# A change to a kernel

A Trainium2 kernel in raw Bass. Each change is traced through the code before it is run; then its result is given, and at the end why.

## The inputs

From the reference program:

~~~python
D_MODEL = 2048
BATCH = 1
SEQ = 128
DEPTH = 1
DEC_BATCH = 1
DEC_SEQ = 512
PAST_LEN = 128
GRID_W = 64
N_HEADS = 12
HEAD_DIM = 128
D_ATTN = N_HEADS * HEAD_DIM
D_SSM = 512
SSM_GROUP = 16
N_GROUPS = D_SSM // SSM_GROUP
STATE_DIM = 64
D_MIX = D_ATTN + D_SSM
D_IN = 3 * D_ATTN + D_SSM
WIN_H = 8
WIN_W = 16
Q_COL_BLOCK = 16
K_COL_BLOCK = 32
N_COL_BLOCKS = GRID_W // Q_COL_BLOCK
CTX_Q_BLOCK = 128
N_EXPERTS = 16
EXPERT_FF = 1024
CAPACITY_FACTOR = 2
EPS = 1e-6
NEG_INF = -1e30
kernel_name = "hymba_natten_s5_ec_diffusion_step"
~~~

The reference program's inputs, by name, type and shape:

~~~text
x_prompt: float32 [1, 128, 2048]
x_sample: float32 [1, 512, 2048]
cache_k: float32 [1, 1, 128, 12, 128]
cache_v: float32 [1, 1, 128, 12, 128]
state_ssm_re: float32 [1, 1, 2, 32, 64]
state_ssm_im: float32 [1, 1, 2, 32, 64]
c: float32 [1, 2048]
c_ctx: float32 [2048]
w_ada: float32 [1, 2048, 12288]
b_ada: float32 [1, 12288]
norm1_g: float32 [1, 2048]
norm2_g: float32 [1, 2048]
w_in: float32 [1, 2048, 5120]
q_norm_g: float32 [1, 128]
k_norm_g: float32 [1, 128]
rel_pos_bias: float32 [1, 12, 15, 31]
ssm_a_re: float32 [1, 2, 32, 64]
ssm_a_im: float32 [1, 2, 32, 64]
ssm_log_dt: float32 [1, 2, 32]
ssm_b_re: float32 [1, 2, 32, 64, 16]
ssm_b_im: float32 [1, 2, 32, 64, 16]
ssm_c_re: float32 [1, 2, 32, 16, 64]
ssm_c_im: float32 [1, 2, 32, 16, 64]
ssm_d: float32 [1, 512]
w_glu: float32 [1, 512, 512]
b_glu: float32 [1, 512]
w_out: float32 [1, 2048, 2048]
w_router: float32 [1, 2048, 16]
w_expert_gate: float32 [1, 16, 2048, 1024]
w_expert_up: float32 [1, 16, 2048, 1024]
w_expert_down: float32 [1, 16, 1024, 2048]
~~~

## The kernel

This version passes the check below. Parts that the changes do not touch are left out, as marked.

~~~python
from contextlib import ExitStack, contextmanager
import math
import numpy as np
import concourse.bass as bass
from concourse import mybir
F32 = mybir.dt.float32
U32 = mybir.dt.uint32
ALU = mybir.AluOpType
ACT = mybir.ActivationFunctionType
AX = mybir.AxisListType.X
P = 128
D = 2048
KT = D // P
N_CTX = 128
N_LAT = 512
TOK = N_CTX + N_LAT
TT = TOK // P
GRID_W = 64
ROWS = N_LAT // GRID_W
HEADS = 12
HD = 128
D_ATTN = HEADS * HD
D_SSM = 512
STATE = 64
SSM_C = 16
MIX_T = (D_ATTN + D_SSM) // P
CHUNKS_M = D_SSM // P
QS = 4
EXPERTS = 16
FF = 1024
CAP_L = 2 * N_LAT // EXPERTS
CAP_C = 2 * N_CTX // EXPERTS
SLOTS = CAP_L + CAP_C
EPS = 1e-6
NEG = -1e30
RPB_W = 31
RPB_H = 15
SPAN = 7 * RPB_W + 32 + 16
RPB_PAD = 16
SEG = 32
NSEG = N_LAT // SEG
BANK = 512
ADA_N = 6 * D // BANK
KEY_START = [0, 64, 192, 256]
VARIANT = [0, 1, 1, 2]
BIAS_OFF = [16, 8, 0]
START = 12
class Chain:
    def __init__(self, eng, sem):
        self.eng, self.sem, self.base, self.k = eng, sem, 0, 0
    def mark(self, ins):
        ins.then_inc(self.sem, 1)
        self.k += 1
    def wait(self):
        self.eng.wait_ge(self.sem, self.base + self.k)
    def link(self, ins):
        self.mark(ins)
        self.wait()
    @contextmanager
    def body(self, i, per):
        start, self.base, self.k = self.base + self.k, self.base + self.k + i * per, 0
        yield
        assert self.k == per, (self.k, per)
        self.base, self.k = start, 0
    def passed(self, n):
        self.base = self.base + n
def trunk_step(nc, t, out):
    ctx = ExitStack()
    with ctx:
        def sb(name, shape, dt=F32):
            return ctx.enter_context(nc.sbuf_tensor(name, shape, dt))
        free = []
        def sem(name):
            return ctx.enter_context(nc.semaphore(name))
        def free_sem(name, start=START):
            s = sem(name)
            free.append((s, start))
            return s
        def apart(eng):
            eng.sem_inc(s_steps, 1)
        mod_d = nc.dram_tensor("mod_rows", (2, 6 * D), F32, kind="Internal").ap()
        h2_d = nc.dram_tensor("h2_rows", (TOK, D), F32, kind="Internal").ap()
        PS = ctx.enter_context(nc.psum_tensor("PS", [P, 8 * BANK], F32))
        def bank(b, n=BANK, at=0):
            return PS[:, b * BANK + at:b * BANK + at + n]
        consts = sb("consts", [P, 352])
        ident, ones = consts[:, 0:128], consts[:, 128:256]
# ... lines 88 to 90 left out
        mixT_ = sb("mixT_", [P, MIX_T * TOK])
# ... lines 92 to 99 left out
        cTv = cT[:, :].rearrange("p (c k) -> p c k", c=2)
# ... lines 101 to 107 left out
        used = [0]
        def at(start):
            used[0] = start
        def take(n, parts=P):
            a = used[0]
            used[0] += n
            assert used[0] <= 31880, used[0]
            return work[0:parts, a:a + n]
# ... lines 116 to 118 left out
        BT = take(2048).rearrange("p (m d c l) -> p m (d c l)", m=4, d=2, c=2)
        CT = take(3072).rearrange("p (m d c l) -> p m d c l", m=4, d=2, c=3)
# ... lines 121 to 130 left out
        cexp = take(2048).rearrange("p (c n) -> p c n", c=2)
        x_in = mixT_[:, 0:D]
        x_n = mixT_[:, D:2 * D]
        bexp = mixT_[:, 4096:4096 + 2048].rearrange("p (c n) -> p c n", c=2)
        bbar = mixT_[:, 6144:6144 + 2048].rearrange("p (c n) -> p c n", c=2)
        bscr = mixT_[:, 8192:8192 + 2048].rearrange("p (c n) -> p c n", c=2)
        at(after_tables)
        w_u = take(2048).rearrange("p (k n) -> p k n", k=KT)
        uT = take(2 * TOK).rearrange("p (d t) -> p d t", d=2)
        BTm = take(512).rearrange("p (d c l) -> p d c l", d=2, c=2)
        CTm = take(768).rearrange("p (d c l) -> p d c l", d=2, c=3)
        E2m = take(512).rearrange("p (c d q s) -> p c d q s", c=2, d=2, q=4)
        E1m = take(256).rearrange("p (c d q s) -> p c d q s", c=2, d=2, q=4)
        lanem = take(24).rearrange("p (n d q) -> p n d q", n=3, d=2)
        finm = take(16).rearrange("p (c d q) -> p c d q", c=2, d=2)
        rot = [take(2 * TOK).rearrange("p (c t) -> p c t", c=2) for _ in range(3)]
        rot_tmp = take(2 * N_LAT).rearrange("p (c t) -> p c t", c=2)
        prod = [take(4 * TOK).rearrange("p (c t) -> p c t", c=4) for _ in range(2)]
        rin = take(2 * TOK).rearrange("p (c t) -> p c t", c=2)
        gsc = take(2 * TOK).rearrange("p (c t) -> p c t", c=2)
        back = mixT_[:, 4 * TOK:8 * TOK].rearrange("p (c t) -> p c t", c=4)
        y_u = mixT_[:, 8 * TOK:9 * TOK]
        w_glu = take(2048).rearrange("p (k n) -> p k n", k=4)
        sig_u = [take(TOK) for _ in range(2)]
        fin_rows = [take(128, 32) for _ in range(2)]
        at(0)
        w_qkv = [take(6144).rearrange("p (k c n) -> p k c n", k=KT, c=3) for _ in range(2)]
        spans = take(HEADS * SPAN).rearrange("p (h s) -> p h s", h=HEADS)
        span = take(SPAN)
        biasm = [take(768).rearrange("p (v n) -> p v n", v=3) for _ in range(2)]
        qT = [take(TOK) for _ in range(2)]
        kT = [take(TOK) for _ in range(2)]
        vS = [take(TOK).rearrange("p (t n) -> p t n", t=TT) for _ in range(2)]
        sq = [take(TOK) for _ in range(2)]
        rstd = take(TOK)
        kc_in = [take(128) for _ in range(2)]
        kcT = [take(128) for _ in range(2)]
# ... lines 168 to 171 left out
        probsT_half = take(2 * P)
        at(0)
        w_out_ring = [take(8192).rearrange("p (k n) -> p k n", k=MIX_T) for _ in range(2)]
        x1 = hT_[:, :].rearrange("p (t d) -> p t d", t=TT)
        scale2 = take(2 * D).rearrange("p (c n) -> p c n", c=2)
        shift2 = take(2 * D).rearrange("p (c n) -> p c n", c=2)
        norm2 = take(D)
        w_r = take(256).rearrange("p (k e) -> p k e", k=KT)
        aff = take(TT * 16).rearrange("p (t e) -> p t e", t=TT)
        stat = take(40).rearrange("p (t n) -> p t n", t=TT)
# ... lines 182 to 196 left out
        RING = 3
# ... lines 198 to 223 left out
        s_ada_mm = free_sem("s_ada_mm")
        s_mod = free_sem("s_mod")
        s_modout = [free_sem(f"s_modout{i}", 16) for i in range(2)]
        s_modrow = sem("s_modrow")
        s_modT = sem("s_modT")
        s_mods = sem("s_mods")
        s_hlat = sem("s_hlat")
        s_hctx = sem("s_hctx")
        s_rows = sem("s_rows")
        s_ract = sem("s_ract")
        s_rdve = sem("s_rdve")
        s_lane = sem("s_lane")
        s_tab = sem("s_tab")
        s_bbar = sem("s_bbar")
        s_bct = sem("s_bct")
        s_bcev = sem("s_bcev")
        s_wu = sem("s_wu")
        s_u = free_sem("s_u")
        s_uev = free_sem("s_uev")
        s_urev = sem("s_urev")
        s_smcopy = sem("s_smcopy")
        s_bu = sem("s_bu")
        s_rmul = free_sem("s_rmul")
        s_rot = sem("s_rot")
        s_radd = sem("s_radd")
        s_scan = free_sem("s_scan")
        s_back = free_sem("s_back")
        s_backp = free_sem("s_backp")
        s_y = free_sem("s_y")
        s_yu = free_sem("s_yu")
        s_g = free_sem("s_g")
        s_finT = sem("s_finT")
        s_finout = sem("s_finout")
        s_wglu = sem("s_wglu")
        s_glu = sem("s_glu")
        s_sig = sem("s_sig")
# ... lines 260 to 292 left out
        s_n2rows = sem("s_n2rows")
        s_ss2 = free_sem("s_ss2")
        s_h2 = sem("s_h2")
        s_x1out = sem("s_x1out")
        s_h2out = [sem(f"s_h2out{i}") for i in range(2)]
        s_h2T = sem("s_h2T")
        s_h2Tev = sem("s_h2Tev")
        s_logit = sem("s_logit")
        s_nmx = sem("s_nmx")
        s_eaff = sem("s_eaff")
        s_aff = sem("s_aff")
        s_affT = sem("s_affT")
        s_affev = sem("s_affev")
        s_top = sem("s_top")
        s_topT = sem("s_topT")
        s_slot = sem("s_slot")
        s_gate2 = sem("s_gate2")
        s_w = [sem(f"s_w{i}") for i in range(RING)]
        s_row = sem("s_row")
        s_gath = [sem(f"s_gath{i}") for i in range(2)]
        s_xsT = sem("s_xsT")
        s_xsev = sem("s_xsev")
        s_gu = free_sem("s_gu")
        s_sg = sem("s_sg")
        s_hh = free_sem("s_hh")
        s_hhT = free_sem("s_hhT")
        s_hhev = sem("s_hhev")
        s_dn = free_sem("s_dn")
        s_ye = free_sem("s_ye")
        s_scat = sem("s_scat")
        s_added = free_sem("s_added")
        s_cload = sem("s_cload")
        s_xss = sem("s_xss")
        s_finm = free_sem("s_finm")
        s_fin = sem("s_fin")
        s_epool = sem("s_epool")
        s_dve = sem("s_dve")
        s_pool = sem("s_pool")
        s_x1sq = sem("s_x1sq")
        s_biased = sem("s_biased")
        s_rsum = sem("s_rsum")
        s_rstd = sem("s_rstd")
        s_h2m = sem("s_h2m")
        y_out, new_k, new_v, st_re, st_im = (out[n] for n in ("y", "new_k", "new_v", "st_re", "st_im"))
        w_in_v = t["w_in"].rearrange("(k p) n -> p k n", p=P)
        w_ada_v = t["w_ada"].rearrange("(k p) n -> p k n", p=P)
        w_out_v = t["w_out"].rearrange("(k p) n -> p k n", p=P)
        w_gate_v = t["w_gate"].rearrange("e (k p) n -> p e k n", p=P)
        w_up_v = t["w_up"].rearrange("e (k p) n -> p e k n", p=P)
        w_down_v = t["w_down"].rearrange("e (k p) n -> p e k n", p=P)
        def windows(a):
            if a == 4:
                return [(64, TT - 1, 0, P)]
            first = KEY_START[a]
            if first % P == 0:
                local = [(64, first // P, 0, P), (64 + P, first // P + 1, 0, P)]
            else:
                return [(0, first // P, 64, P), (P, first // P + 1, 0, P), (64 + 256, None, 0, P),
                        (2 * P, first // P + 2, 0, 64)]
            return local + [(64 + 256, None, 0, P)]
        def min_heads(n):
            return min(n, HEADS) if isinstance(n, int) else n
        def heads_in_turn(eng, step):
            step(0, 0, 0, None)
            with eng.Fori(0, HEADS // 2 - 1) as i:
                step(2 * i + 1, 1, i, 2 * i)
                step(2 * i + 2, 0, i + 1, 2 * i + 1)
            step(HEADS - 1, 1, HEADS // 2 - 1, HEADS - 2)
            step(None, 0, None, HEADS - 1)
        block = ctx.enter_context(nc.Block())
        @block.sync
        def _(sp):
            for s, n in free:
                sp.sem_inc(s, n)
            sp.dma_start(consts[:, :], t["consts"]).then_inc(s_const, 16)
            with sp.Fori(0, TT) as i:
                sp.wait_ge(s_xn, START + i)
                apart(sp)
                sp.dma_start(x_in, t["x"][bass.ds(i * P, P), :]).then_inc(s_x, 16)
            with sp.Fori(0, ADA_N // 2) as i:
                for s in range(2):
                    n = 2 * i + s
                    sp.wait_ge(s_ada_mm, START + n - 1)
                    apart(sp)
                    sp.wait_ge(s_mod, START + n - 1)
                    apart(sp)
                    sp.dma_start(w_ada_ring[s], w_ada_v[:, :, bass.ds(n * BANK, BANK)]).then_inc(s_ada[s], 16)
                    sp.dma_start(b_ada_ring[s], t["b_ada"][:, bass.ds(n * BANK, BANK)].to_broadcast([2, BANK]))\
                        .then_inc(s_ada[s], 16)
            for s in range(2):
                sp.wait_ge(s_modout[s], 16 + 16 * (ADA_N // 2))
            for c in range(2):
                sp.dma_start(modrow[c * 32:(c + 1) * 32, :], mod_d[c, 0:2 * D].rearrange("(r n) -> r n", n=P))\
                    .then_inc(s_modrow, 16)
            sp.wait_ge(s_bct, 8)
            sp.wait_ge(s_modT, 1)
            sp.dma_start(w_glu, t["w_glu"].rearrange("(k p) n -> p k n", p=P)).then_inc(s_wglu, 16)
            with sp.Fori(0, CHUNKS_M) as m:
                sp.wait_ge(s_u, START + m)
                apart(sp)
                sp.dma_start(w_u, w_in_v[:, :, bass.ds(m * P + 3 * D_ATTN, P)]).then_inc(s_wu, 16)
            sp.wait_ge(s_mixu, 4)
            sp.wait_ge(s_finout, 32)
            for qc in range(16):
                src = bass.AP(t["rpb"].tensor, qc, [[RPB_W, 8], [RPB_W * RPB_H, HEADS], [1, SPAN]])
                sp.dma_start(spans[qc * 8:(qc + 1) * 8, :, :], src).then_inc(s_span, 16)
            with sp.Fori(0, HEADS // 2) as i:
                for s in range(2):
                    h = 2 * i + s
                    sp.wait_ge(s_vmm, START + 2 * h - 2)
                    apart(sp)
                    for j in range(3):
                        sp.dma_start(w_qkv[s][:, :, j, :], w_in_v[:, :, bass.ds(h * P + j * D_ATTN, P)])\
                            .then_inc(s_wqkv[s], 16)
                    sp.wait_ge(s_kcT, START + h - 1)
                    apart(sp)
                    sp.wait_ge(s_pv, START + 5 * h - 5)
                    apart(sp)
                    sp.dma_start(kc_in[s], t["cache_k"][:, bass.ds(h * P, P)]).then_inc(s_cache[s], 16)
                    sp.dma_start(vc[s], t["cache_v"][:, bass.ds(h * P, P)]).then_inc(s_cache[s], 16)
            sp.wait_ge(s_pv, START + 5 * HEADS)
            sp.wait_ge(s_o, START + 5 * HEADS)
            for s in range(2):
                sp.wait_ge(s_kvout[s], 32 + 32 * (HEADS // 2))
            sp.dma_start(x1, t["x"].rearrange("(t p) d -> p t d", p=P)).then_inc(s_xre, 16)
            with sp.Fori(0, 2) as i:
                for s in range(2):
                    n = 2 * i + s
                    sp.wait_ge(s_omm, START + 5 * n - 5)
                    apart(sp)
                    sp.dma_start(w_out_ring[s], w_out_v[:, :, bass.ds(n * BANK, BANK)]).then_inc(s_wout[s], 16)
                    sp.wait_ge(s_x1, START + 5 * n - 5)
                    apart(sp)
                    for c in range(2):
                        sp.dma_start(gate1[s][:, c, :],
# ... lines 428 to 438 left out
            with sp.Fori(0, EXPERTS) as e:
                for j in range(6):
# ... lines 441 to 449 left out
                    else:
                        src = w_down_v[:, bass.ds(e, 1), :, (j - 4) * 1024:(j - 3) * 1024]
                        dst = w_ring[j % RING].rearrange("p (k n) -> p k n", k=8)
                    sp.dma_start(dst, src.rearrange("p e k n -> p (e k) n")).then_inc(s_w[j % RING], 16)
            sp.wait_ge(s_scat, 16 * EXPERTS)
        @block.scalar
        def _(act):
# ... lines 457 to 460 left out
            for dst, name in ((r_are, "a_re"), (r_aim, "a_im"), (r_h0r, "h0_re"), (r_h0i, "h0_im")):
                act.dma_start(dst, t[name]).then_inc(s_rows, 16)
            act.wait_ge(s_bzero, 2)
            for c, name in enumerate(("b_re", "b_im")):
# ... lines 465 to 484 left out
            act.activation(r_tmp[7], r_tmp[5], ACT.Sin).then_inc(s_ract, 1)
            with act.Fori(0, TT) as i:
                act.wait_ge(s_x, 16 * (i + 1))
                act.wait_ge(s_xt, START + 4 * i)
                act.activation(x_n, x_in, ACT.Square, accum_out=small[:, 0:1]).then_inc(s_xsum, 1)
                act.wait_ge(s_xsum, i + 1)
                act.wait_ge(s_eps, 1)
                act.activation(small[:, 1:2], small[:, 0:1], ACT.Sqrt, bias=eps[:, :], scale=1 / D).then_inc(s_xss, 1)
                for b in range(4):
                    act.wait_ge(s_xt, START + 4 * i + b + 1)
                    act.activation(hT[:, 4 * b:4 * b + 4, bass.ds(i * P, P)], bank(4 + b).rearrange("p (k t) -> p k t", k=4),
                                   ACT.Copy).then_inc(s_xev, 1)
            with act.Fori(0, ADA_N // 2) as i:
                for s in range(2):
                    act.wait_ge(s_mod, START + 2 * i + s + 1)
                    act.dma_start(mod_d[:, bass.ds((2 * i + s) * BANK, BANK)], mod_ring[s]).then_inc(s_modout[s], 16)
            for n in range(4):
                act.wait_ge(s_bct, n + 1)
                c, d = n // 2, n % 2
                dst = BT.rearrange("p m (d c l) -> p d c m l", d=2, c=2)[:, d, c]
                act.activation(dst, bank(4 + n).rearrange("p (m l) -> p m l", m=4), ACT.Copy).then_inc(s_bcev, 1)
            for n in range(4):
                act.wait_ge(s_bct, 4 + n + 1)
                c, d = n // 2, n % 2
                src = bank(n).rearrange("p (m l) -> p m l", m=4)
                if c == 0:
                    act.activation(CT[:, :, d, 0, :], src, ACT.Copy)
                act.activation(CT[:, :, d, c + 1, :], src, ACT.Copy, scale=-1.0).then_inc(s_bcev, 1)
            act.wait_ge(s_bcev, 8)
            act.wait_ge(s_mods, 1)
            act.wait_ge(s_xev, START + 4 * TT)
            for k in range(KT):
                act.activation(hT[:, k, N_LAT:TOK], hT[:, k, N_LAT:TOK], ACT.Identity, bias=shift1[:, k:k + 1],
                               scale=scale1[:, k:k + 1]).then_inc(s_hctx, 1)
            act.wait_ge(s_tab, 1)
            with act.Fori(0, CHUNKS_M) as m:
                act.wait_ge(s_y, START + 8 * m)
                act.wait_ge(s_back, START + 8 * m)
                act.wait_ge(s_backp, START + 8 * m)
                act.wait_ge(s_finm, START + 8 * m)
                one = [(BTm.rearrange("p d c l -> p (d c l)"), BT[:, bass.ds(m, 1), :].rearrange("p m l -> p (m l)")),
                       (CTm.rearrange("p d c l -> p (d c l)"),
                        CT.rearrange("p m d c l -> p m (d c l)")[:, bass.ds(m, 1), :].rearrange("p m l -> p (m l)"))]
                for dst, src in ((E2m, E2), (E1m, E1)):
                    src = src.rearrange("p c (d m q) s -> p (c d) m (q s)", d=2, m=4)[:, :, bass.ds(m, 1), :]
                    one.append((dst.rearrange("p c d q s -> p (c d) (q s)"), src.rearrange("p a m n -> p a (m n)")))
                for n, which in enumerate((0, 5, 6)):
                    src = lanev[:, which, :].rearrange("p (d m q) -> p d m q", d=2, m=4)[:, :, bass.ds(m, 1), :]
                    one.append((lanem[:, n], src.rearrange("p d m q -> p d (m q)")))
                for dst, src in one:
                    act.activation(dst, src, ACT.Copy).then_inc(s_smcopy, 1)
                act.wait_ge(s_u, START + m + 1)
                act.wait_ge(s_yu, START + m)
                act.activation(uT[:, 0, 0:N_LAT].rearrange("p (r c) -> p r c", r=ROWS),
                               bank(6).rearrange("p (c r) -> p r c", r=ROWS), ACT.Copy).then_inc(s_uev, 1)
                act.activation(uT[:, 0, N_LAT:TOK], bank(7, N_CTX), ACT.Copy).then_inc(s_uev, 1)
                act.wait_ge(s_yu, START + m + 1)
                act.activation(gT[:, bass.ds(m, 1), :].rearrange("p m t -> p (m t)"), y_u, ACT.Gelu_apprx_tanh)\
                    .then_inc(s_g, 1)
            act.wait_ge(s_finT, 1)
            for c in range(2):
                act.activation(fin_rows[c], bank(6, P, P * c)[0:32, :], ACT.Copy).then_inc(s_sig, 1)
            act.wait_ge(s_sig, 2)
            act.dma_start(st_re, fin_rows[0]).then_inc(s_finout, 16)
            act.dma_start(st_im, fin_rows[1]).then_inc(s_finout, 16)
            for mo in range(4):
                act.wait_ge(s_glu, mo + 1)
                if mo >= 2:
                    act.wait_ge(s_mixu, mo - 1)
                act.activation(sig_u[mo % 2], bank(2 * (mo % 2), TOK), ACT.Sigmoid, bias=b_glu_c[:, mo:mo + 1])\
                    .then_inc(s_sig, 1)
            def slot(g, gs, k):
# ... lines 557 to 565 left out
                if 1 <= k < 6:
# ... lines 567 to 570 left out
                    if w == 4 * P:
                        act.activation(probsT_half[64:P, 0:P], bank(7, P)[64:P, :], ACT.Copy)
                        act.activation(probsT_half[0:64, P:2 * P], bank(7, P, 3 * P)[0:64, :], ACT.Copy)
                        act.activation(probsT[:, 0:2 * P], bank(7, 2 * P, P), ACT.Copy).then_inc(s_pTev, 1)
                    else:
                        act.activation(probsT[:, 0:w], bank(7, w), ACT.Copy).then_inc(s_pTev, 1)
            def root(h, which):
                act.wait_ge(s_ss, START + 2 * h + which + 1)
                act.activation(rstd, bank(4, TOK), ACT.Sqrt, bias=eps[:, :], scale=1 / HD).then_inc(s_root, 1)
            def step(h, s, pair, g):
# ... lines 581 to 589 left out
                act.wait_ge(s_kcT, START + h + 1)
                act.activation(kcT[s], bank(5, P), ACT.Copy).then_inc(s_kcev, 1)
                act.wait_ge(s_kmm, h + 1)
                act.activation(sq[1], bank(2 - 2 * s, TOK), ACT.Square).then_inc(s_sq, 1)
# ... lines 594 to 600 left out
                act.wait_ge(s_knT, h + 1)
                act.activation(knat[s], bank(5, P), ACT.Copy).then_inc(s_knev, 1)
                act.wait_ge(s_knev, START + h + 1)
                act.dma_start(new_k[:, bass.ds(h * P, P)], knat[s]).then_inc(s_kvout[s], 16)
                slot(g, gs, 3)
                slot(g, gs, 4)
                act.wait_ge(s_vmm, START + 2 * h + 1)
                act.wait_ge(s_pv, START + 5 * h - 5)
                act.activation(vS[s][:, 0:4, :].rearrange("p t n -> p (t n)"), bank(2 * s), ACT.Copy).then_inc(s_vev, 1)
                slot(g, gs, 5)
                act.wait_ge(s_vmm, START + 2 * h + 2)
                act.activation(vS[s][:, 4, :], bank(2 * s + 1, P), ACT.Copy).then_inc(s_vev, 1)
                act.wait_ge(s_vev, START + 2 * h + 2)
                act.dma_start(new_v[:, bass.ds(h * P, P)], vS[s][:, 4, :]).then_inc(s_kvout[s], 16)
                slot(g, gs, 6)
            act.wait_ge(s_padz, 1)
            heads_in_turn(act, step)
            with act.Fori(0, 2) as i:
                for s in range(2):
                    n = 2 * i + s
                    for tt in range(TT):
                        act.wait_ge(s_x1, START + 5 * n + tt + 1)
                        act.wait_ge(s_ss2, START + 5 * n + tt)
                        act.activation(junk, x1[:, tt, bass.ds(n * BANK, BANK)], ACT.Square,
                                       accum_out=ssq[:, tt, bass.ds(n, 1)]).then_inc(s_ss2, 1)
            for tt in range(TT):
                act.wait_ge(s_ssum, tt + 1)
# ... lines 628 to 643 left out
            act.wait_ge(s_logit, TT)
            act.dma_start(gate2[0:CAP_L, :], mod_d[1:2, 5 * D:6 * D].to_broadcast([CAP_L, D])).then_inc(s_gate2, 16)
            act.dma_start(gate2[CAP_L:SLOTS, :], mod_d[0:1, 5 * D:6 * D].to_broadcast([CAP_C, D])).then_inc(s_gate2, 16)
            def tokens_out(e, s):
                for b in range(4):
                    act.wait_ge(s_xsT, 4 * e + b + 1)
                    act.activation(xsT[s][:, 4 * b:4 * b + 4, :].rearrange("p k s -> p (k s)"),
                                   bank(5 - b % 2, 4 * SLOTS), ACT.Copy).then_inc(s_xsev, 1)
            def hidden_out(e, f):
                act.wait_ge(s_hhT, START + 2 * e + f + 1)
                act.activation(actT[:, 4 * f:4 * f + 4, :].rearrange("p k s -> p (k s)"), bank(4 + f, 4 * SLOTS), ACT.Copy)\
                    .then_inc(s_hhev, 1)
            def expert(e, s, last=False):
                for f in range(2):
                    act.wait_ge(s_gu, START + 4 * e + 2 * f + 1)
                    act.wait_ge(s_hh, START + 2 * e)
                    act.activation(act_g[:, f * BANK:(f + 1) * BANK], bank(2 * f)[0:SLOTS, :], ACT.Silu).then_inc(s_sg, 1)
                act.wait_ge(s_dn, START + 4 * e)
                hidden_out(e, 0)
                if not last:
                    tokens_out(e + 1, 1 - s)
                hidden_out(e, 1)
            act.wait_ge(s_x1out, 16 * TT)
            tokens_out(0, 0)
            with act.Fori(0, EXPERTS // 2 - 1) as i:
                expert(2 * i, 0)
                expert(2 * i + 1, 1)
            expert(EXPERTS - 2, 0)
            expert(EXPERTS - 1, 1, last=True)
        @block.tensor
        def _(pe):
            def turn(dst, src, parts=P):
                return pe.transpose(dst, src, ident[0:parts, 0:parts])
            pe.wait_ge(s_const, 16)
            pe.wait_ge(s_small, 96)
# ... lines 679 to 681 left out
            pe.wait_ge(s_rdve, 3)
            for n, src in enumerate((r_tmp[2], r_tmp[7], r_tmp[6], r_tmp[10], r_tmp[11], r_h0r, r_h0i)):
                last = turn(bank(1, 32, 32 * n), src, 32)
            last.then_inc(s_lane, 1)
            with pe.Fori(0, TT) as i:
                pe.wait_ge(s_xn, START + i + 1)
                for b in range(4):
                    pe.wait_ge(s_xev, START + 4 * i)
                    for k in range(4):
                        last = turn(bank(4 + b, P, k * P), x_n[:, (4 * b + k) * P:(4 * b + k + 1) * P])
                    last.then_inc(s_xt, 1)
            pe.wait_ge(s_ct, 1)
            with pe.Fori(0, ADA_N // 2) as i:
                for s in range(2):
                    pe.wait_ge(s_ada[s], 32 * (i + 1))
                    pe.wait_ge(s_mod, START + 2 * i + s - 1)
                    for k in range(KT):
                        last = pe.matmul(bank(2 + s)[0:2, :], cTv[:, :, k], w_ada_ring[s][:, k, :],
                                         start=(k == 0), stop=(k == KT - 1))
                    last.then_inc(s_ada_mm, 1)
            pe.wait_ge(s_bbar, 1)
            pe.wait_ge(s_xev, START + 4 * TT)
            for n in range(4):
                c, d = n // 2, n % 2
                for m in range(4):
                    last = turn(bank(4 + n, P, m * P), bbar[:, c, (d * 4 + m) * P:(d * 4 + m + 1) * P])
                last.then_inc(s_bct, 1)
            pe.wait_ge(s_cload, 256)
            pe.wait_ge(s_mod, START + ADA_N)
            pe.wait_ge(s_pcol, 2)
            for n in range(4):
                c, d = n // 2, n % 2
                for m in range(4):
                    last = turn(bank(n, P, m * P), cexp[:, c, (d * 4 + m) * P:(d * 4 + m + 1) * P])
                last.then_inc(s_bct, 1)
            pe.wait_ge(s_modrow, 32)
            pe.wait_ge(s_bcev, 4)
            turn(bank(4, 64), modrow, 64).then_inc(s_modT, 1)
            def bu(m, j):
                q, d = j // 2, j % 2
                pe.wait_ge(s_rmul, START + 8 * m + j)
                rows = slice(32 * q, 32 * q + 32)
                for c in range(2):
                    for col, n in ((0, N_LAT), (N_LAT, N_CTX)):
                        last = pe.matmul(bank(2 * c, n, col), BTm[rows, d, c, :], uT[rows, d, col:col + n],
                                         start=True, stop=True)
                last.then_inc(s_bu, 1)
            def y(m, j):
                q, d = j // 2, j % 2
                pe.wait_ge(s_back, START + 8 * m + j + 1)
                pe.wait_ge(s_backp, START + 8 * m + j + 1)
                if j == 0:
                    pe.wait_ge(s_yu, START + m)
                for col, n in ((0, N_LAT), (N_LAT, N_CTX)):
                    for x, kind in enumerate((0, 1, 2, 2)):
                        last = pe.matmul(bank(4, n, col)[32 * q:32 * q + 32, :], CTm[:, d, kind, 32 * q:32 * q + 32],
                                         back[:, x, col:col + n], start=(d == 0 and x == 0), stop=(d == 1 and x == 3))
                last.then_inc(s_y, 1)
            with pe.Fori(0, CHUNKS_M) as m:
                pe.wait_ge(s_wu, 16 * (m + 1))
                pe.wait_ge(s_uev, START + 2 * m)
                pe.wait_ge(s_bcev, 8)
                for col, n, ready in ((0, N_LAT, s_hlat), (N_LAT, N_CTX, s_hctx)):
                    for k in range(KT):
                        pe.wait_ge(ready, k + 1)
                        last = pe.matmul(bank(6, n, col), w_u[:, k, :], hT[:, k, col:col + n], start=(k == 0),
                                         stop=(k == KT - 1))
                last.then_inc(s_u, 1)
                pe.wait_ge(s_smcopy, 7 * (m + 1))
                pe.wait_ge(s_uev, START + 2 * (m + 1))
                pe.wait_ge(s_urev, m + 1)
                bu(m, 0)
                for j in range(8):
                    if j < 7:
                        bu(m, j + 1)
                    y(m, j)
            pe.wait_ge(s_fin, CHUNKS_M)
            for c in range(2):
                last = turn(bank(6, P, P * c)[0:32, :], fin[:, 32 * c:32 * c + 32])
            last.then_inc(s_finT, 1)
            pe.wait_ge(s_wglu, 16)
            pe.wait_ge(s_g, START + CHUNKS_M)
            for mo in range(4):
                if mo >= 2:
                    pe.wait_ge(s_sig, 2 + mo - 1)
                for col, n in ((0, N_LAT), (N_LAT, N_CTX)):
                    for mk in range(4):
                        last = pe.matmul(bank(2 * (mo % 2), n, col), w_glu[:, mk, mo * P:(mo + 1) * P],
                                         gT[:, mk, col:col + n], start=(mk == 0), stop=(mk == 3))
                last.then_inc(s_glu, 1)
            def slot(g, gs, k):
                if g is None:
                    return
                if k < 5:
# ... lines 776 to 782 left out
                    if k < 4:
                        pe.matmul(bank(6, 256), q, kT[gs][:, KEY_START[k]:KEY_START[k] + 256], start=True, stop=True)
                        pe.matmul(bank(6, P, 256), q, kcT[gs], start=True, stop=True).then_inc(s_sc, 1)
                    else:
                        pe.matmul(bank(6, P), q, kT[gs][:, N_LAT:TOK], start=True, stop=True).then_inc(s_sc, 1)
                if 1 <= k < 6:
                    n = 5 * g + k - 1
# ... lines 790 to 814 left out
            def values(h, s, tile):
                if tile == 0:
                    pe.wait_ge(s_qn, h + 1)
                for k in range(KT):
                    last = pe.matmul(bank(2 * s, P, tile * P), hT[:, k, tile * P:(tile + 1) * P], w_qkv[s][:, k, 2, :],
                                     start=(k == 0), stop=(k == KT - 1))
                if tile >= 3:
                    last.then_inc(s_vmm, 1)
# ... lines 823 to 906 left out
            turn(bank(0, 16, 16)[0:SLOTS, :], top_f, 16).then_inc(s_topT, 1)
            def turn_tokens(e, s, landed, first=False):
                pe.wait_ge(s_gath[s], landed)
                for b in range(4):
                    if b == 1 and not first:
                        pe.wait_ge(s_hhev, 2 * e - 1)
                    if b >= 2:
                        pe.wait_ge(s_xsev, 4 * e + b - 1)
                    for k in range(4):
                        last = turn(bank(5 - b % 2, SLOTS, k * SLOTS), xs[s][:, (4 * b + k) * P:(4 * b + k + 1) * P], SLOTS)
                    last.then_inc(s_xsT, 1)
            def turn_hidden(e, f):
                pe.wait_ge(s_hh, START + 2 * e + f + 1)
                for k in range(4):
                    last = turn(bank(4 + f, SLOTS, k * SLOTS), act_h[:, (4 * f + k) * P:(4 * f + k + 1) * P], SLOTS)
                last.then_inc(s_hhT, 1)
            def expert(e, s, pair, last_one=False):
                pe.wait_ge(s_xsev, 4 * e + 4)
                for j in range(4):
# ... lines 926 to 954 left out
        def _(dve):
            ch = Chain(dve, s_dve)
            TT_, TS_, STT = dve.tensor_tensor, dve.tensor_scalar, dve.scalar_tensor_tensor
# ... lines 958 to 974 left out
            MAGIC = 1.5 * 2.0 ** 23
# ... lines 976 to 998 left out
            ch.link(TT_(r[8], r[8], r_aim, ALU.mult))
            ch.mark(TT_(r[10], r[10], r[13], ALU.add))
            ch.link(TT_(r[11], r[11], r[8], ALU.subtract))
            ch.mark(TT_(r[10], r[10], r[12], ALU.mult))
            TT_(r[11], r[11], r[12], ALU.mult).then_inc(s_rdve, 1)
            dve.wait_ge(s_lane, 1)
            dve.tensor_copy(lane[:, :], bank(1, 224)).then_inc(s_pcol, 1)
            with dve.Fori(0, TT) as i, ch.body(i, 1):
                dve.wait_ge(s_xss, i + 1)
                ch.link(dve.reciprocal(small[:, 9:10], small[:, 1:2]))
                TS_(x_n, x_in, small[:, 9:10], None, ALU.mult).then_inc(s_xn, 1)
            ch.passed(TT)
            with dve.Fori(0, ADA_N // 2) as i:
                for s in range(2):
                    dve.wait_ge(s_ada_mm, START + 2 * i + s + 1)
                    dve.wait_ge(s_modout[s], 16 + 16 * i)
                    TT_(mod_ring[s], bank(2 + s)[0:2, :], b_ada_ring[s], ALU.add).then_inc(s_mod, 1)
            dve.wait_ge(s_modT, 1)
            for c in range(2):
                ch.mark(STT(scale1[:, c * 16:c * 16 + 16], bank(4, 16, c * 32 + 16), 1.0, norm1_c, ALU.add, ALU.mult))
                last = dve.tensor_copy(shift1[:, c * 16:c * 16 + 16], bank(4, 16, c * 32))
                if c == 0:
                    ch.mark(last)
            last.then_inc(s_mods, 1)
            ch.wait()
            dve.wait_ge(s_mods, 1)
            dve.wait_ge(s_xev, START + 4 * TT)
            for k in range(KT):
                TS_(hT[:, k, 0:N_LAT], hT[:, k, 0:N_LAT], scale1[:, 16 + k:17 + k], shift1[:, 16 + k:17 + k], ALU.mult,
                    ALU.add).then_inc(s_hlat, 1)
            def rotate_in(m, j):
                dve.wait_ge(s_rot, 8 * m + j + 1)
                dve.wait_ge(s_bu, 8 * m + j + 1)
                R = rot[j % 3]
                for x, (src, ph) in enumerate(((0, 0), (2, 1), (2, 0), (0, 1))):
                    last = TT_(prod[j % 2][:, x], bank(src, TOK), R[:, ph], ALU.mult)
                last.then_inc(s_rmul, 1)
# ... lines 1036 to 1065 left out
            with dve.Fori(0, CHUNKS_M) as m, ch.body(m, 18):
# ... lines 1067 to 1081 left out
                dve.wait_ge(s_g, START + m)
                STT(y_u, uT[:, 0, :], ssm_d_c[:, bass.ds(m, 1)], bank(4, TOK), ALU.mult, ALU.add).then_inc(s_yu, 1)
            ch.passed(18 * CHUNKS_M)
            ch.link(dve.tensor_copy(small[:, 8:9], fin[:, 0:1]))
            dve.sem_inc(s_fin, CHUNKS_M)
            for mo in range(4):
                dve.wait_ge(s_sig, 2 + mo + 1)
                dve.wait_ge(s_g, START + CHUNKS_M)
                ch.mark(TT_(mixT[:, HEADS + mo, 0:N_LAT].rearrange("p (c r) -> p r c", r=ROWS),
                            gT[:, mo, 0:N_LAT].rearrange("p (r c) -> p r c", r=ROWS),
# ... lines 1092 to 1098 left out
            def slot(g, gs, k):
                if g is None:
                    return
                if k < 5:
# ... lines 1103 to 1105 left out
                    if k < 4:
                        dve.wait_ge(s_biasm, START + g + 1)
                        TT_(bank(6, 256), bank(6, 256), biasm[gs][:, VARIANT[k], :], ALU.add).then_inc(s_biased, 1)
                        dve.wait_ge(s_biased, 4 * g + k + 1)
                    dve.tensor_reduce(small[:, 2 + b:3 + b], bank(6, w), AX, ALU.max, negate=True).then_inc(s_mx, 1)
                if k >= 2:
                    a, n = k - 2, 5 * g + k - 2
# ... lines 1113 to 1115 left out
                if k < 5:
# ... lines 1117 to 1119 left out
                    TS_(probs[b][:, 64:64 + w], probs[b][:, 64:64 + w], small[:, 6 + b:7 + b], None, ALU.mult)\
                        .then_inc(s_pn, 1)
            def normed(h, s, which, dst, src, gain, done):
                dve.wait_ge(s_root, START + 2 * h + which + 1)
                dve.reciprocal(rstd, rstd).then_inc(s_rstd, 1)
                dve.wait_ge(s_rstd, 2 * h + which + 1)
                STT(dst, bank(src, TOK), gain, rstd, ALU.mult, ALU.mult).then_inc(done, 1)
            def step(h, s, pair, g):
                gs = 1 - s
                if h is None:
                    for k in range(7):
                        slot(g, gs, k)
                    return
                slot(g, gs, 0)
                normed(h, s, 0, qT[s], 2 * s, q_gain[:, :], s_qn)
                slot(g, gs, 1)
                normed(h, s, 1, kT[s], 2 - 2 * s, k_gain, s_kn)
                for k in range(2, 7):
                    slot(g, gs, k)
# ... lines 1139 to 1155 left out
            def norm(tt):
                c = 0 if tt < 4 else 1
                dve.wait_ge(s_nroot, tt + 1)
                ch.link(dve.reciprocal(stat[:, tt, 1:2], stat[:, tt, 5:6]))
                if tt >= 2:
                    dve.wait_ge(s_h2out[tt % 2], 16 * (tt // 2))
                    dve.wait_ge(s_h2T, 4 * (tt - 1))
                STT(h2[tt % 2], x1[:, tt, :], stat[:, tt, 1:2], scale2[:, c, :], ALU.mult, ALU.mult).then_inc(s_h2m, 1)
            def route(tt):
                dve.wait_ge(s_logit, tt + 1)
                dve.tensor_reduce(stat[:, tt, 2:3], bank(4 + tt % 2, 16), AX, ALU.max, negate=True).then_inc(s_nmx, 1)
                dve.wait_ge(s_eaff, tt + 1)
                ch.link(dve.reciprocal(stat[:, tt, 4:5], stat[:, tt, 3:4]))
                TS_(aff[:, tt, :], aff[:, tt, :], stat[:, tt, 4:5], None, ALU.mult).then_inc(s_aff, 1)
# ... lines 1170 to 1196 left out
            def expert(e, s):
                for f in range(2):
# ... lines 1199 to 1201 left out
                    cols = slice(f * BANK, (f + 1) * BANK)
                    TT_(act_h[:, cols], bank(2 * f + 1)[0:SLOTS, :], act_g[:, cols], ALU.mult).then_inc(s_hh, 1)
                dve.wait_ge(s_added, START + e)
                for j in range(4):
# ... lines 1206 to 1213 left out
        def _(pool):
            ch = Chain(pool, s_pool)
            TT_ = pool.tensor_tensor
            pool.memset(mixT_[:, 4096:4096 + 2048], 0.0).then_inc(s_bzero, 1)
            pool.memset(cexp.rearrange("p c n -> p (c n)"), 0.0).then_inc(s_bzero, 1)
            def complex_product(re, im, a, b, scratch):
                t0, t1 = scratch
                ch.mark(TT_(t0, a[0], b[0], ALU.mult))
                ch.link(TT_(t1, a[1], b[1], ALU.mult))
                ch.link(TT_(re, t0, t1, ALU.subtract))
                ch.mark(TT_(t0, a[0], b[1], ALU.mult))
                ch.link(TT_(t1, a[1], b[0], ALU.mult))
                ch.link(TT_(im, t0, t1, ALU.add))
            pool.wait_ge(s_bload, 64)
            pool.wait_ge(s_pcol, 2)
            def spread(x):
                return x.rearrange("p (t n) -> p t n", t=32)
# ... lines 1231 to 1255 left out
            def table(m, j):
# ... lines 1257 to 1262 left out
                R = rot[j % 3]
                e1 = [E1m[:, c, d, q, :].unsqueeze(2).to_broadcast([P, NSEG, SEG]) for c in range(2)]
                e2 = [E2m[:, c, d, q, :].unsqueeze(1).to_broadcast([P, NSEG, SEG]) for c in range(2)]
                def grid(x):
                    return x[:, 0:N_LAT].rearrange("p (a s) -> p a s", a=NSEG)
# ... lines 1268 to 1275 left out
            def add_parts(m, j):
                n = 8 * m + j
                pool.wait_ge(s_rmul, START + n + 1)
                apart(pool)
                pool.wait_ge(s_scan, START + n)
                apart(pool)
                pr = prod[j % 2]
                ch.mark(TT_(rin[:, 0], pr[:, 0], pr[:, 1], ALU.add))
                TT_(rin[:, 1], pr[:, 2], pr[:, 3], ALU.subtract).then_inc(s_radd, 1)
# ... lines 1285 to 1336 left out
            def gather(e, s):
                if not isinstance(e, int) or e > 1:
                    pool.wait_ge(s_scat, 16 * e - 16)
                    apart(pool)
                    pool.wait_ge(s_xsT, 4 * e - 4)
                    apart(pool)
                pool.tensor_copy(row_now[s], slot_row[:, bass.ds(e, 1)] if not isinstance(e, int) else
                                 slot_row[:, e:e + 1]).then_inc(s_row, 1)
                pool.wait_ge(s_row, e + 1)
                apart(pool)
                pool.indirect_dma_start(xs[s], None, h2_d, bass.IndirectOffsetOnAxis(ap=row_now[s], axis=0))\
                    .then_inc(s_gath[s], 16)
            def scatter(e, s):
                if not isinstance(e, int) or e > 0:
                    pool.wait_ge(s_scat, 16 * e)
                    apart(pool)
                pool.sem_inc(s_added, 1)
                pool.wait_ge(s_ye, START + 4 * e + 4)
                apart(pool)
                pool.indirect_dma_start(y_out, bass.IndirectOffsetOnAxis(ap=row_now[s], axis=0), y_e[s], None,
                                        compute_op=ALU.add).then_inc(s_scat, 16)
# ... lines 1358 to 1372 left out
def kernel(**inputs):
# ... lines 1374 to 1403 left out
    t = {n: nc.dram_tensor(f"in_{n}", v.shape, _mybir.dt.from_np(v.dtype), kind="ExternalInput").ap()
         for n, v in arrays.items()}
    shapes = {"y": (TOK, D), "new_k": (P, D_ATTN), "new_v": (P, D_ATTN), "st_re": (32, P), "st_im": (32, P)}
    out = {n: nc.dram_tensor(f"out_{n}", s, F32, kind="ExternalOutput").ap() for n, s in shapes.items()}
# ... lines 1408 to 1415 left out
~~~

## The check

Each version is built for the chip and then run in the instruction-level simulator with its race detector on. The run must end, and the outputs must be finite and agree with the reference within bounds. A version can fail by a data race, a semaphore race, a deadlock, NaN or inf, wrong values, a read of memory that it has not written, or a refusal by the build. The simulator fills memory that was never written with NaN and refuses most reads of bytes that still belong to an earlier tile.

## Change 1, to the kernel above

~~~diff
--- before.py
+++ after.py
@@ -40,7 +40,8 @@
 SEG = 32
 NSEG = N_LAT // SEG
 BANK = 512
-ADA_N = 6 * D // BANK
+ADA_MIX = 2 * D // BANK
+ADA_LATE = 4 * D // (8 * CHUNKS_M)
 KEY_START = [0, 64, 192, 256]
 VARIANT = [0, 1, 1, 2]
 BIAS_OFF = [16, 8, 0]
@@ -150,9 +151,15 @@
         gsc = take(2 * TOK).rearrange("p (c t) -> p c t", c=2)
         back = mixT_[:, 4 * TOK:8 * TOK].rearrange("p (c t) -> p c t", c=4)
         y_u = mixT_[:, 8 * TOK:9 * TOK]
+        fin_rows = [take(128, 32) for _ in range(2)]
+        b_late = [take(ADA_LATE, 1) for _ in range(2)]
+        row_late = [take(ADA_LATE, 2) for _ in range(2)]
+        before_late = used[0]
+        w_late = [x.rearrange("p (k n) -> p k n", k=KT)
+                  for x in (mixT_[:, 9 * TOK:9 * TOK + KT * ADA_LATE], take(KT * ADA_LATE))]
+        at(before_late)
         w_glu = take(2048).rearrange("p (k n) -> p k n", k=4)
         sig_u = [take(TOK) for _ in range(2)]
-        fin_rows = [take(128, 32) for _ in range(2)]
         at(0)
         w_qkv = [take(6144).rearrange("p (k c n) -> p k c n", k=KT, c=3) for _ in range(2)]
         spans = take(HEADS * SPAN).rearrange("p (h s) -> p h s", h=HEADS)
@@ -238,6 +245,10 @@
         s_bct = sem("s_bct")
         s_bcev = sem("s_bcev")
         s_wu = sem("s_wu")
+        s_late = [sem(f"s_late{i}") for i in range(2)]
+        s_late_mm = free_sem("s_late_mm")
+        s_late_row = free_sem("s_late_row")
+        s_late_out = [free_sem(f"s_late_out{i}", 16) for i in range(2)]
         s_u = free_sem("s_u")
         s_uev = free_sem("s_uev")
         s_urev = sem("s_urev")
@@ -302,7 +313,6 @@
         s_eaff = sem("s_eaff")
         s_aff = sem("s_aff")
         s_affT = sem("s_affT")
-        s_affev = sem("s_affev")
         s_top = sem("s_top")
         s_topT = sem("s_topT")
         s_slot = sem("s_slot")
@@ -325,10 +335,8 @@
         s_xss = sem("s_xss")
         s_finm = free_sem("s_finm")
         s_fin = sem("s_fin")
-        s_epool = sem("s_epool")
         s_dve = sem("s_dve")
         s_pool = sem("s_pool")
-        s_x1sq = sem("s_x1sq")
         s_biased = sem("s_biased")
         s_rsum = sem("s_rsum")
         s_rstd = sem("s_rstd")
@@ -369,7 +377,7 @@
                 sp.wait_ge(s_xn, START + i)
                 apart(sp)
                 sp.dma_start(x_in, t["x"][bass.ds(i * P, P), :]).then_inc(s_x, 16)
-            with sp.Fori(0, ADA_N // 2) as i:
+            with sp.Fori(0, ADA_MIX // 2) as i:
                 for s in range(2):
                     n = 2 * i + s
                     sp.wait_ge(s_ada_mm, START + n - 1)
@@ -380,19 +388,29 @@
                     sp.dma_start(b_ada_ring[s], t["b_ada"][:, bass.ds(n * BANK, BANK)].to_broadcast([2, BANK]))\
                         .then_inc(s_ada[s], 16)
             for s in range(2):
-                sp.wait_ge(s_modout[s], 16 + 16 * (ADA_N // 2))
+                sp.wait_ge(s_modout[s], 16 + 16 * (ADA_MIX // 2))
             for c in range(2):
                 sp.dma_start(modrow[c * 32:(c + 1) * 32, :], mod_d[c, 0:2 * D].rearrange("(r n) -> r n", n=P))\
                     .then_inc(s_modrow, 16)
             sp.wait_ge(s_bct, 8)
             sp.wait_ge(s_modT, 1)
-            sp.dma_start(w_glu, t["w_glu"].rearrange("(k p) n -> p k n", p=P)).then_inc(s_wglu, 16)
+            sp.wait_ge(s_tab, 1)
             with sp.Fori(0, CHUNKS_M) as m:
                 sp.wait_ge(s_u, START + m)
                 apart(sp)
                 sp.dma_start(w_u, w_in_v[:, :, bass.ds(m * P + 3 * D_ATTN, P)]).then_inc(s_wu, 16)
+                for j in range(8):
+                    sp.wait_ge(s_late_mm, START + 8 * m + j - 1)
+                    apart(sp)
+                    cols = bass.ds(m * (8 * ADA_LATE) + (2 * D + j * ADA_LATE), ADA_LATE)
+                    sp.dma_start(w_late[j % 2], w_ada_v[:, :, cols]).then_inc(s_late[j % 2], 16)
+                    sp.dma_start(b_late[j % 2], t["b_ada"][:, cols]).then_inc(s_late[j % 2], 16)
+            sp.wait_ge(s_late_mm, START + 8 * CHUNKS_M)
+            sp.dma_start(w_glu, t["w_glu"].rearrange("(k p) n -> p k n", p=P)).then_inc(s_wglu, 16)
             sp.wait_ge(s_mixu, 4)
             sp.wait_ge(s_finout, 32)
+            for s in range(2):
+                sp.wait_ge(s_late_out[s], 16 + 16 * (4 * CHUNKS_M))
             for qc in range(16):
                 src = bass.AP(t["rpb"].tensor, qc, [[RPB_W, 8], [RPB_W * RPB_H, HEADS], [1, SPAN]])
                 sp.dma_start(spans[qc * 8:(qc + 1) * 8, :, :], src).then_inc(s_span, 16)
@@ -494,7 +512,7 @@
                     act.wait_ge(s_xt, START + 4 * i + b + 1)
                     act.activation(hT[:, 4 * b:4 * b + 4, bass.ds(i * P, P)], bank(4 + b).rearrange("p (k t) -> p k t", k=4),
                                    ACT.Copy).then_inc(s_xev, 1)
-            with act.Fori(0, ADA_N // 2) as i:
+            with act.Fori(0, ADA_MIX // 2) as i:
                 for s in range(2):
                     act.wait_ge(s_mod, START + 2 * i + s + 1)
                     act.dma_start(mod_d[:, bass.ds((2 * i + s) * BANK, BANK)], mod_ring[s]).then_inc(s_modout[s], 16)
@@ -538,6 +556,13 @@
                 act.activation(uT[:, 0, 0:N_LAT].rearrange("p (r c) -> p r c", r=ROWS),
                                bank(6).rearrange("p (c r) -> p r c", r=ROWS), ACT.Copy).then_inc(s_uev, 1)
                 act.activation(uT[:, 0, N_LAT:TOK], bank(7, N_CTX), ACT.Copy).then_inc(s_uev, 1)
+                for j in range(8):
+                    act.wait_ge(s_late_mm, START + 8 * m + j + 1)
+                    act.wait_ge(s_late_out[j % 2], 16 + 16 * (4 * m + j // 2))
+                    act.activation(row_late[j % 2], bank(6 + j % 2, ADA_LATE)[0:2, :], ACT.Copy).then_inc(s_late_row, 1)
+                    act.wait_ge(s_late_row, START + 8 * m + j + 1)
+                    act.dma_start(mod_d[:, bass.ds(m * (8 * ADA_LATE) + (2 * D + j * ADA_LATE), ADA_LATE)], row_late[j % 2])\
+                        .then_inc(s_late_out[j % 2], 16)
                 act.wait_ge(s_yu, START + m + 1)
                 act.activation(gT[:, bass.ds(m, 1), :].rearrange("p m t -> p (m t)"), y_u, ACT.Gelu_apprx_tanh)\
                     .then_inc(s_g, 1)
@@ -691,7 +716,7 @@
                         last = turn(bank(4 + b, P, k * P), x_n[:, (4 * b + k) * P:(4 * b + k + 1) * P])
                     last.then_inc(s_xt, 1)
             pe.wait_ge(s_ct, 1)
-            with pe.Fori(0, ADA_N // 2) as i:
+            with pe.Fori(0, ADA_MIX // 2) as i:
                 for s in range(2):
                     pe.wait_ge(s_ada[s], 32 * (i + 1))
                     pe.wait_ge(s_mod, START + 2 * i + s - 1)
@@ -707,7 +732,7 @@
                     last = turn(bank(4 + n, P, m * P), bbar[:, c, (d * 4 + m) * P:(d * 4 + m + 1) * P])
                 last.then_inc(s_bct, 1)
             pe.wait_ge(s_cload, 256)
-            pe.wait_ge(s_mod, START + ADA_N)
+            pe.wait_ge(s_mod, START + ADA_MIX)
             pe.wait_ge(s_pcol, 2)
             for n in range(4):
                 c, d = n // 2, n % 2
@@ -737,9 +762,17 @@
                         last = pe.matmul(bank(4, n, col)[32 * q:32 * q + 32, :], CTm[:, d, kind, 32 * q:32 * q + 32],
                                          back[:, x, col:col + n], start=(d == 0 and x == 0), stop=(d == 1 and x == 3))
                 last.then_inc(s_y, 1)
+            def late_rows(m, j):
+                pe.wait_ge(s_late[j % 2], 32 * (4 * m + j // 2 + 1))
+                pe.wait_ge(s_late_row, START + 8 * m + j - 1)
+                dst = bank(6 + j % 2, ADA_LATE)[0:2, :]
+                for k in range(KT):
+                    pe.matmul(dst, cTv[:, :, k], w_late[j % 2][:, k, :], start=(k == 0), stop=False)
+                pe.matmul(dst, ones[0:1, 0:2], b_late[j % 2], start=False, stop=True).then_inc(s_late_mm, 1)
             with pe.Fori(0, CHUNKS_M) as m:
                 pe.wait_ge(s_wu, 16 * (m + 1))
                 pe.wait_ge(s_uev, START + 2 * m)
+                pe.wait_ge(s_late_row, START + 8 * m)
                 pe.wait_ge(s_bcev, 8)
                 for col, n, ready in ((0, N_LAT, s_hlat), (N_LAT, N_CTX, s_hctx)):
                     for k in range(KT):
@@ -754,6 +787,7 @@
                 for j in range(8):
                     if j < 7:
                         bu(m, j + 1)
+                    late_rows(m, j)
                     y(m, j)
             pe.wait_ge(s_fin, CHUNKS_M)
             for c in range(2):
@@ -1008,7 +1042,7 @@
                 ch.link(dve.reciprocal(small[:, 9:10], small[:, 1:2]))
                 TS_(x_n, x_in, small[:, 9:10], None, ALU.mult).then_inc(s_xn, 1)
             ch.passed(TT)
-            with dve.Fori(0, ADA_N // 2) as i:
+            with dve.Fori(0, ADA_MIX // 2) as i:
                 for s in range(2):
                     dve.wait_ge(s_ada_mm, START + 2 * i + s + 1)
                     dve.wait_ge(s_modout[s], 16 + 16 * i)
~~~

### Trace

1. Hunks, in order.
   - Constants: `ADA_N` becomes `ADA_MIX = 2 * D // BANK` = 8, and `ADA_LATE = 4 * D // (8 * CHUNKS_M)` = 256 is added.
   - Buffers: `fin_rows` moves. `b_late`, `row_late` and `w_late` are added, one `w_late` slot in `mixT_` and one over `w_glu`/`sig_u`.
   - Semaphores: `s_late` (2), `s_late_mm`, `s_late_row` and `s_late_out` (2) are added. `s_affev`, `s_epool` and `s_x1sq` are removed.
   - sync: shorter ada loop, new wait on `s_tab`, late loads inside the `m` loop, `w_glu` load moved after it, final waits on `s_late_out`.
   - scalar: shorter ada loop; per `j`, a copy from bank 6 or 7 into `row_late`, then a DMA to `mod_d`.
   - tensor: shorter loop and `s_mod` bound; `late_rows(m, j)` into banks 6/7; new wait on `s_late_row` at the top of each `m`.
   - vector: shorter ada loop.

2. Constants and columns. `CHUNKS_M` is defined above `BANK`, so the name exists. Late columns start at 4096 + 2048m + 256j: the first is 4096, m=1 j=3 is 6912, and m=3 j=7 is 12032, ending at 12288 = 6·D. The mix loop covers 8·512 = 4096. The row is covered once, with no gap.

3. Space. `w_late[0]` takes `mixT_` columns 5760 to 9856 of 10240. In `work`, the tail after `gsc` grows from 3584 to 256+512+512+4096 = 5376 floats. `after_tables` depends on left-out lines, so the total cannot be formed. Semaphores rise by six and fall by three. A hidden use of a removed name cannot be excluded, but no printed line has one.

4. Does `w_late[0]` overwrite live bytes? It overlaps `bexp`, `bbar` and `bscr`. The tensor engine's turns of `bbar` precede `s_bct` reaching 8, which sync awaits, and `s_tab` is awaited too; its increment is left out. `y_u` ends at 5760 and `back` at 5120, so neither meets it. Later, `mixT[:, HEADS + mo, ...]` starts at 7680. That write follows `dve.wait_ge(s_g, START + CHUNKS_M)`, which follows y(3,7), issued after late_rows(3,7). The Trainium skill states that matmuls start and complete in program order, so this overlap is ordered.

5. `w_late[1]` against `w_glu` and `sig_u`: the `w_glu` load now follows `sp.wait_ge(s_late_mm, START + 8 * CHUNKS_M)`, so all 32 reads are done. `sig_u` is written after `s_glu`, which needs `w_glu`. The old ada rings are finished before `s_modout` is satisfied at 16+16·4 = 80. These reuses hold.

6. Load ring.
   - m=0 j=0 waits for 11 and j=1 for 12, both met by the starting 12. j=2 waits for 13, so late(0,0) is done.
   - m=1 j=0 waits for 19, seven matmul groups, which includes (0,6), the last user of slot 0. m=3 j=7 waits for 42, thirty groups, which includes (3,5).
   - The tensor engine awaits 32·(4m+j//2+1): 32 at (0,0), 192 at (1,3), 512 at (3,7). Each slot receives exactly 32 per visit, and the next pair is issued only after a group that consumed the full 32.

   The count is exact, with no mixing of two loads.

7. `row_late` ring. scalar waits for `s_late_out` at 16 for (0,0), 96 for (1,3) and 256 for (3,6). Per slot there are four DMAs per m, so the previous one has landed. `act.wait_ge(s_late_row, START + 8 * m + j + 1)` stands before the DMA, so the copy has completed. Sync ends at 16+256 = 272. The `mod_d` readers for gate1 and later come after that wait.

8. Operands. `cTv[:, :, k]` is [128,2] and `w_late` is [128,256]; the bias product has K=1 with `ones[0:1, 0:2]` and `b_late` on one partition. Both pairs agree in contraction, and the output is 256 fp32 in one bank. The first matmul starts with `start=(k == 0)`, and no other group is open in that bank. These are legal.

9. Could the engines wait in a cycle? In trip m, sync needs only late groups of trip m. The tensor engine needs copies up to j−2, and scalar needs groups up to j plus its own DMAs. The next `w_u` follows the eight loads, and no late group of trip m needs it. scalar's gelu for m follows its late copies, while vector asks only for `s_g` at START+m, the previous gelu. No cycle appears in the printed lines; table, scan and rotate_back are partly left out.

10. Bank 6/7 reuse within the loop. The u matmul at the top of trip m waits `s_late_row` START+8m, so all earlier copies are done. late_rows(m,0) comes after `s_uev` START+2(m+1), so the u copies are done. late_rows(m,2) waits for START+8m+1, copy (m,0). Inside the loop the banks are guarded.

11. Who next writes bank 6 after the loop? `turn(bank(6, P, P * c)[0:32, :], fin[...])`, guarded only by `pe.wait_ge(s_fin, CHUNKS_M)`. The last wait on `s_late_row` is at late_rows(3,7): START+30, thirty copies, ending with copy (3,5). Copy (3,6), the 31st, reads `bank(6, ADA_LATE)[0:2, :]` and is not covered by it. Does `s_fin` cover it?

12. `s_fin` comes from `dve.sem_inc(s_fin, CHUNKS_M)`, after `y_u` for m=3 and one linked copy. Before that, vector waits for `s_g` START+3, the gelu of m=2, which scalar issues before copy (3,6). Between copy (3,6) and the gelu of m=3, scalar increments only `s_late_row` and `s_late_out`. The gelu of m=3 itself waits `s_yu` START+4, so it cannot order anything ahead of that `y_u`. The hidden vector lines are unchanged by the diff and cannot name the new semaphores. Sync waits on `s_late_out` only after its `w_glu` load, and `s_wglu` is awaited by the tensor engine after the turns. No path closes it.

13. The overlap is real. The scalar read touches bank 6, partitions 0–1, columns 0–255; the two turns write partitions 0–31, columns 0–255. The Trainium skill says two engines in the same bank and 32-partition quadrant must be separated by a semaphore, and that the hardware does not arbitrate. Scalar also waits for the DMA of (3,4) before copy (3,6), which can delay it. A late copy would also read state values instead of a modulation row. Copy (3,7) uses bank 7, which these turns do not touch.

14. Weighing. Counts, rings, columns and operands hold. The unordered pair in bank 6 is present on every run as a missing order, though actual corruption depends on timing. The unseen space total and hidden names rank below it. The forecast is that the race detector reports the tensor engine's `fin` transpose against scalar's copy of late group (3,6).

Verdict before the run: it fails with a data race (chance of passing: 7 in 100).

### Result

The version failed with a data race.

~~~text
PsumBankConflict: PSUM bank conflict (core 0): PE WRITE(PS) and the earlier Activation READ(PS) both use PSUM bank 6, partitions 0-31, and nothing orders them: the earlier instruction is Activation instruction #200 and engine PE is only synchronized with Activation instructions through #198.
Prior Instruction I-823 : ACT Activation wait:S[s_late_out0]>=R[Activation_tmp_820] out=[dt.float32@work_set+26920:[[31880, 2], [1, 256]]] in=[dt.float32@PS_set+3072:[[4096, 2], [1, 256]], 0, 1, 0] func=ActivationFunctionType.Copy  update:S[s_late_row]++1
Current Instruction I-2169 :  PE Matmult wait:S[s_fin]>=4 out=[dt.float32@PS_set+3072:[[4096, 32], [1, 128]]] in=[dt.float32@consts_set:[[352, 128], [1, 128]], dt.float32@fin_set:[[64, 128], [1, 32]]] start_tensor_calc=True stop_tensor_calc=True is_transpose=True tile_size=(128, 32) tile_position=(0, 0) 
~~~

## Trying a fix

Steps 11 to 13 found it: I-2169, the fin transpose into PSUM bank 6 behind s_fin >= 4, has no order after I-823, the scalar copy that raises s_late_row. Activation instruction #200 fits copy (3,6), and PE is synchronized only through #198.

~~~diff
--- before.py
+++ after.py
@@ -791,4 +791,5 @@
                     y(m, j)
             pe.wait_ge(s_fin, CHUNKS_M)
+            pe.wait_ge(s_late_row, START + 8 * CHUNKS_M)
             for c in range(2):
                 last = turn(bank(6, P, P * c)[0:32, :], fin[:, 32 * c:32 * c + 32])
~~~

The wait for 12 + 32 = 44 needs all 32 late copies, so both copy (3,6) in bank 6 and copy (3,7) in bank 7 precede anything the tensor engine issues later. Those copies need only late groups already issued and their own stores, so no cycle arises. The count is the final one and no space is added. A second hidden fault, in the reuse of work columns or in left-out lines, remains the main risk. Chance of passing: 87 in 100.

The patched version passed the check.

The run confirms that the wait at `START + 8 * CHUNKS_M` orders the transpose; the patched version was not run on a chip. It cures the fault. START+31 would do for bank 6, so the overlap of copy (3,7) with the transposes is given up. The forecast's "need only late groups already issued and their own stores" is too narrow: scalar reaches them past `act.wait_ge(s_yu, START + m)` and other waits.

## Why change 1 failed

The rule comes from the message and the PSUM page: two engines on one bank and quadrant need ordering. Before the change, scalar's bank 6 reads in this loop were the `uT` copies, which the `s_uev` wait at START+2(m+1) covered. That page says hardware neither arbitrates nor stalls, so a chip is exposed to a collision if the two overlap, and to a wrong modulation row if the copy comes after a transpose (not run).

The trace in hindsight. The forecast before the first run was right. Steps 11 and 12 decided it, and both hold.

One step is false, harmlessly. Step 9 says "sync needs only late groups of trip m"; at m=1, j=0 the wait is 19, seven groups of trip 0, as step 6 itself counts.

The message settles step 3's open space total: `row_late[0]` sits at 26920, so the two rows end at 27432 and `w_late[1]` at 31528, below 31880. It also shows the build succeeded, so no removed semaphore name was still needed. Steps 4, 9 and 12 leaned in part on left-out lines, for `s_tab` and the vector code; the patched version's pass supports steps 4 and 9 in the simulator only.

To carry over. When a loop gains one engine's accesses to a PSUM bank and another engine's wait for them lags behind, recount at loop exit which accesses that wait never covers, and check the other engine's next access to the same bank and quadrant after the loop against them.
